# A change to a kernel

A Trainium2 kernel in Tile. Each change is traced through the code before it is run; then its result is given, and at the end why.

## The inputs

From the reference program:

~~~python
D_MODEL = 1024
BATCH = 1
SEQ = 2048
DEPTH = 1
CHUNK = 64
MIX_WIDTH = D_MODEL
RET_WIDTH = MIX_WIDTH // 2
RWKV_WIDTH = MIX_WIDTH - RET_WIDTH
RET_HEADS = 4
RET_HEAD_DIM = RET_WIDTH // RET_HEADS
RWKV_HEAD_DIM = 64
RWKV_HEADS = RWKV_WIDTH // RWKV_HEAD_DIM
DECAY_LORA = 64
AAA_LORA = 64
GATE_LORA = 128
RWKV_COLS = 3 * RWKV_WIDTH + DECAY_LORA + AAA_LORA + GATE_LORA
IN_COLS = 4 * RET_WIDTH + RWKV_COLS
N_GROUPS = 4
EXPERTS_PER_GROUP = 8
N_EXPERTS = N_GROUPS * EXPERTS_PER_GROUP
TOP_K = 2
D_EXPERT = 512
MOE_BLOCK = 128
ROPE_BASE = 10000.0
NORM_EPS = 1e-6
RET_GN_EPS = 1e-5
RWKV_GN_EPS = 64e-5
kernel_name = 'hymba_retnet_rwkv7_hiermoe_block'
_drawn_inputs = setup_inputs
def setup_inputs(seed: int = 0) -> dict:
    key = jax.random.key(seed)
    ks = jax.random.split(key, 24)
    L, D = DEPTH, D_MODEL
    nrm = lambda k, shape, s: jax.random.normal(k, shape, jnp.float32) * s
    return {
        'x': nrm(ks[0], (BATCH, SEQ, D), 1.0),
        'norm1_gain': 1.0 + nrm(ks[1], (L, D), 0.02),
        'w_in': nrm(ks[2], (L, D, IN_COLS), D ** -0.5),
        'ret_gn_gain': 1.0 + nrm(ks[3], (L, RET_WIDTH), 0.02),
        'rwkv_mu': jax.random.uniform(ks[4], (L, RWKV_COLS), jnp.float32),
        'rwkv_w0': nrm(ks[5], (L, RWKV_WIDTH), 0.5) + 0.5,
        'rwkv_w_up': nrm(ks[6], (L, DECAY_LORA, RWKV_WIDTH), 0.5 * DECAY_LORA ** -0.5),
        'rwkv_a0': nrm(ks[7], (L, RWKV_WIDTH), 0.5),
        'rwkv_a_up': nrm(ks[8], (L, AAA_LORA, RWKV_WIDTH), 0.5 * AAA_LORA ** -0.5),
        'rwkv_g_up': nrm(ks[9], (L, GATE_LORA, RWKV_WIDTH), GATE_LORA ** -0.5),
        'rwkv_k_k': 0.85 + nrm(ks[10], (L, RWKV_WIDTH), 0.05),
        'rwkv_k_a': 1.0 + nrm(ks[11], (L, RWKV_WIDTH), 0.05),
        'rwkv_r_k': nrm(ks[12], (L, RWKV_HEADS, RWKV_HEAD_DIM), 0.1),
        'rwkv_gn_gain': 1.0 + nrm(ks[13], (L, RWKV_WIDTH), 0.02),
        'w_out': nrm(ks[14], (L, MIX_WIDTH, D), MIX_WIDTH ** -0.5),
        'norm2_gain': 1.0 + nrm(ks[15], (L, D), 0.02),
        'w_route_group': nrm(ks[16], (L, D, N_GROUPS), D ** -0.5),
        'b_route_group': nrm(ks[17], (L, N_GROUPS), 0.01),
        'w_route_expert': nrm(ks[18], (L, D, N_EXPERTS), D ** -0.5),
        'b_route_expert': nrm(ks[19], (L, N_EXPERTS), 0.01),
        'w_gate': nrm(ks[20], (L, N_EXPERTS, D, D_EXPERT), D ** -0.5),
        'w_up': nrm(ks[21], (L, N_EXPERTS, D, D_EXPERT), D ** -0.5),
        'w_down': nrm(ks[22], (L, N_EXPERTS, D_EXPERT, D), D_EXPERT ** -0.5),
        'final_norm_gain': 1.0 + nrm(ks[23], (D,), 0.02),
    }
def setup_inputs(seed=0):
    import zlib
    import numpy as np
    out = dict(_drawn_inputs(seed))
    spreads = {}
    factors = {'ret_gn_gain': 13.111,
     'rwkv_k_k': 24.046,
     'rwkv_gn_gain': 14.589,
     'b_route_group': 24.42,
     'b_route_expert': 14.198,
     'final_norm_gain': 8.472,
     'norm2_gain': 4.261}
    for name, (base, spread) in spreads.items():
        noise = np.random.default_rng([zlib.crc32(name.encode()), seed]).standard_normal(out[name].shape)
        drawn = base * np.exp(spread * noise) if base else spread * noise
        out[name] = __import__('jax').numpy.asarray(drawn.astype(out[name].dtype))
    for name, factor in factors.items():
        out[name] = (out[name] * factor).astype(out[name].dtype)
    return out
~~~

## The kernel

This version passes the check below. Parts that the changes do not touch are left out, as marked.

~~~python
import math
from contextlib import ExitStack
import numpy as np
import concourse.bass as bass
import concourse.tile as tile
from concourse import mybir
F32 = mybir.dt.float32
F32R = mybir.dt.float32r
BF16 = mybir.dt.bfloat16
I32 = mybir.dt.int32
AF = mybir.ActivationFunctionType
ALU = mybir.AluOpType
AX = mybir.AxisListType
PSUM = bass.MemoryType.PSUM
DRAM = bass.MemoryType.DRAM
S = 2048
TS = 2176
D = 1024
G = 512
NG = S // G
SG = 256
C0 = math.exp(-0.5)
# ... lines 23 to 26 left out
PRI, PRW, PRF, PRC, PRO = 2000, 10000, 9000, 10000, 0
PB = (2,) * 6 + (1,) * 4
XPL = (1, 3, 5)
NAH = 0
# ... lines 31 to 34 left out
N2 = 16
def more(e):
# ... lines 37 to 42 stand in the diff
def _const_blob():
    p = np.arange(128)
    parts = []
    def add(name, a):
        a = np.asarray(a, np.float32).reshape(128, -1)
        off = sum(x.shape[1] for x in parts)
        CC[name] = (off, a.shape[1])
        parts.append(a)
    same = (p[:, None] // 64 == p[None, :] // 64).astype(np.float32)
    add("ident", np.eye(128))
    add("blk2", 2.0 * same)
# ... lines 54 to 56 left out
    g = 1.0 - np.exp2(-5.0 - np.arange(4, dtype=np.float64))
    lg = np.log(g)
# ... lines 59 to 63 left out
    for h in range(4):
        e = np.exp(lg[h] * np.abs(n - m))
        dm.append(np.where((m // 64) <= (n // 64), e, 0.0) * RSC)
    add("dmask", np.concatenate(dm, 1))
    add("qdec", np.stack([np.exp(lg[h] * (p + 1.0)) * RSC for h in range(4)], 1))
    add("kdec", np.stack([np.exp(lg[h] * (127.0 - p)) for h in range(4)], 1))
    return cst, np.ascontiguousarray(np.concatenate(parts, 1)), [float(x) for x in np.exp(lg * 128.0)]
# ... lines 71 to 77 left out
def _const_blob2():
    p = np.arange(128)
    off, parts = {}, []
    def add(name, a):
        a = np.asarray(a, np.float32)
        off[name] = (sum(x.shape[1] for x in parts), a.shape[1])
        parts.append(a)
    add("ident", np.eye(128))
# ... lines 86 to 88 left out
    row = lambda a: np.broadcast_to(np.asarray(a, np.float32)[None], (128, len(a)))
# ... lines 90 to 96 left out
def _rope_tables():
    half = 64
    inv = np.float32(10000.0) ** (-(np.arange(half, dtype=np.float32)) / np.float32(half))
    inv = (10000.0 ** (-np.arange(half, dtype=np.float64) / half)).astype(np.float32)
    ang = (np.arange(S, dtype=np.float32)[None, :] * inv[:, None]).astype(np.float32)
    c, s = np.cos(ang.astype(np.float64)), np.sin(ang.astype(np.float64))
    return (np.concatenate([c, c], 0).astype(np.float32), np.concatenate([s, -s], 0).astype(np.float32))
def build(tc, A, out, dbg=None, phases=3):
    nc = tc.nc
    V, SC, GP, PE, SY = nc.vector, nc.scalar, nc.gpsimd, nc.tensor, nc.sync
    es = ExitStack()
    dram = es.enter_context(tc.tile_pool(name="dram", bufs=1, space=DRAM))
    pf_d = dram.tile([22, 128, S], F32, name="pf_d")
# ... lines 110 to 114 left out
    nl_d = dram.tile([16, 32, 32, 32], F32, name="nl_d")
    xl_d = dram.tile([16, 32, 32, 32], F32, name="xl_d")
# ... lines 117 to 124 stand in the diff
        hx = pool.tile([128, n], F32, name=f"rs_h{n}", tag=f"rsh{n}")
        V.tensor_scalar(y.bitcast(I32), v.bitcast(I32), 1, None, op0=ALU.arith_shift_right)
        V.tensor_scalar(y.bitcast(I32), y.bitcast(I32), -1.0, float(0x5F3759DF), op0=ALU.mult, op1=ALU.add)
        V.tensor_scalar(hx, v, -0.5, None, op0=ALU.mult)
        for _ in range(3):
# ... lines 130 to 133 left out
    def split_w(hl, raw):
        SC.copy(hl[:, 0], raw)
        V.tensor_tensor(hl[:, 1], raw, hl[:, 0].bitcast(F32), op=ALU.subtract)
    def split_ps(ps, dst_h, dst_l):
        SC.copy(dst_h, ps)
        V.tensor_tensor(dst_l, ps, dst_h.bitcast(F32), op=ALU.subtract)
    rw, ga = ExitStack(), ExitStack()
    def opener(stack, side):
        return lambda n, b, **kw: stack.enter_context(tc.tile_pool(name=n, bufs=b, side=side, reuse_waits="tile", **kw))
    lp, gp = opener(rw, "left"), opener(ga, "right")
    tr, rp, sm, cp = lp("tr", 8), lp("rp", 1), lp("sm", 2), lp("cp", 1)
    pb, pr, py, pz = lp("pb", 2, space=PSUM), lp("pr", 1, space=PSUM), lp("py", 1, space=PSUM), lp("pz", 1, space=PSUM)
    gc, xp, ntp = gp("gc", 1), gp("xp", 1), gp("ntp", 1)
    wh, wr, ev, rk, rc = gp("wh", 3), gp("wr", 4), gp("ev", 3), gp("rk", 2), gp("rc", 4)
    pj, pkb = gp("pj", 2, space=PSUM), gp("pk", 1, space=PSUM)
    if True:
        cst = cp.tile([128, CST.shape[1]], F32, name="cst")
        SY.dma_start(cst, A["cst"])
        csg = gc.tile([128, CSG.shape[1]], F32, name="csg")
        SY.dma_start(csg, A["csg"])
# ... lines 154 to 156 left out
        ident, blk2, sel2, maskp = cc("ident"), cc("blk2"), cc("sel2"), cc("maskp")
        scanm, dmask, qdec, kdec = cc("scanm"), cc("dmask", csg), cc("qdec", csg), cc("kdec", csg)
        pcol = cp.tile([128, 42], F32, name="pcol")
        SY.dma_start(pcol, A["pcol"])
        def pcl(n, i):
            o, _ = PC[n]
# ... lines 163 to 178 left out
        SY.dma_start(lw, A["gup"])
        g1c = cp.tile([128, 8], F32, name="g1c")
        SY.dma_start(g1c, A["g1c"])
# ... lines 182 to 187 left out
        srt = gc.tile([128, 4, 128], F32, name="srt")
        V.memset(srt, 0.0)
        inv_ = [cp.tile([128, 4, 2, 128], F32, name=f"inv{i}") for i in range(2)]
        for b_ in inv_:
            GP.memset(b_, 0.0)
        mbd = cp.tile([128, 4, 128], F32, name="mbd")
        GP.memset(mbd, 0.0)
        wbd = cp.tile([128, 4, 128], F32, name="wbd")
        GP.memset(wbd, 0.0)
        def soon():
            return tc.high_priority(offset=PRI)
        def wchunk(src):
            raw = wr.tile([128, 512], F32, name="wraw")
            SY.dma_start(raw, src)
            hl = wh.tile([128, 2, 512], F32R, name="whl")
            with soon():
# ... lines 204 to 214 stand in the diff
                    mm(ps, wa, n[:, 1], False, False)
                    mm(ps, wb, n[:, 0], False, kh == 1 and k == 3)
            return ps
        def gemm_v(i, nT):
            ps = [pj.tile([128, 2, 256], F32, name="pj") for _ in range(2)]
            for kh in range(4):
# ... lines 221 to 226 stand in the diff
                            n = nT[kh * 2 + k]
                            mm(ps[q][:, z], n[:, 0, sl], wa, z + k + kh == 0, False)
                            mm(ps[q][:, z], n[:, 1, sl], wa, False, False)
                            mm(ps[q][:, z], n[:, 0, sl], wb, False, z == 1 and k == 1 and kh == 3)
            return ps
        XN = {}
        def norm_a(g):
            ss = sm.tile([128, 4, 2], F32, name="ss1")
            for tt in range(4):
                r0 = g * G + tt * 128
                if g == 0:
                    xr = ntp.tile([128, 2, 512], F32, name=f"nT{tt}")
                    SY.dma_start(xr.rearrange("p z c -> p (z c)"), A["x"][r0:r0 + 128, :])
                for hf in range(2):
                    if g == 0:
                        xt = xr[:, hf]
                    else:
                        xt = ev.tile([128, 512], F32, name="ev")
                        SY.dma_start(xt, A["x"][r0:r0 + 128, hf * 512:(hf + 1) * 512])
                    SC.activation(xt, xt, AF.Square, accum_out=ss[:, tt, hf:hf + 1])
            xs = []
            for k in range(8):
                xs.append(xp.tile([128, 512], F32, name=f"x{k}"))
                SY.dma_start(xs[k], A["xt"][k * 128:(k + 1) * 128, g * G:(g + 1) * G])
            v = sm.tile([128, 4], F32, name="v1")
            V.tensor_tensor(v, ss[:, :, 0], ss[:, :, 1], op=ALU.add)
# ... lines 253 to 259 stand in the diff
            rsb = ev.tile([128, 512], F32, name="ev")
# ... lines 261 to 269 stand in the diff
                nT.append(n)
            return nT
        def lora(g, fo):
            x2 = wh.tile([128, 2, 512], F32R, name="whl")
            lo, hi, W = slice(0, 64), slice(64, 128), {}
# ... lines 275 to 281 stand in the diff
                for z in range(2):
                    mm(ps, W[j][:, z, f * 128:(f + 1) * 128], x2[:, j], z == 0, z == 1)
                t = xp.tile([128, 512], F32, name=f"x{j * 4 + f}")
                SC.activation(t, ps, AF.Tanh, bias=(ha0 if j else hw0)[:, f:f + 1], scale=0.5)
# ... lines 286 to 298 stand in the diff
                                       op0=ALU.mult, op1=ALU.add)
                V.scalar_tensor_tensor(fo[:, 0:1], prevc[:, ti:ti + 1], pcl("mu", ti), fo[:, 0:1],
                                       op0=ALU.mult, op1=ALU.add)
                V.tensor_copy(prevc[:, ti:ti + 1], ps[:, 511:512])
                if ti == 12:
                    SC.activation(fo[0:64], fo[0:64], AF.Tanh)
                    fo12 = fo
                    continue
                elif ti == 13:
# ... lines 308 to 313 stand in the diff
            V.tensor_reduce(s1, y3, axis=AX.X, op=ALU.add)
            V.tensor_scalar(s1, s1, -1.0 / hd, None, op0=ALU.mult)
            GP.tensor_tensor(y3, y3, s1[:, :, None].to_broadcast([128, nh, hd]), op=ALU.add)
            SC.activation(sq, y, AF.Square)
            v1 = sm.tile([128, nh], F32, name=f"hv{nh}", tag=f"hv{nh}")
            V.tensor_reduce(v1, sq.rearrange("p (h d) -> p h d", h=nh), axis=AX.X, op=ALU.add)
            V.tensor_scalar(v1, v1, 1.0 / hd, eps, op0=ALU.mult, op1=ALU.add)
# ... lines 321 to 342 stand in the diff
            for i in range(4):
                SC.activation(f3(kkr)[:, i], f3(kt)[:, i], AF.Copy, scale=pcl("k_k", i))
                SC.activation(f3(kk2)[:, i], f3(kt)[:, i], AF.Square, scale=pcl("k_k", i))
            iw, wt = tmp(), sg_
            for i in range(4):
# ... lines 348 to 353 stand in the diff
            inv8 = sm.tile([128, 8], F32, name="inv8")
# ... lines 355 to 363 stand in the diff
            V.tensor_scalar(arv[:, :, 0:1], c8(kkr)[:, :, 0:1], -1.0, None, op0=ALU.mult)
            V.tensor_tensor(arv[:, :, 64:128], c8(rt), c8(wt), op=ALU.mult)
            V.tensor_copy(wc.rearrange("p f c -> p (f c)")[:, :, None], c8(wt)[:, :, 63:64])
            bk = tr.tile([128, 8, 128], F32, name="bk", bufs=1)
            V.tensor_tensor(inv, psi.rearrange("p f t -> p (f t)"), kkr, op=ALU.mult)
            V.scalar_tensor_tensor(inv, ta, 1.0, inv, op0=ALU.add, op1=ALU.mult)
            for h in range(2):
                hs = slice(h * 64, h * 64 + 64)
                V.tensor_tensor(bk[hs, :, h * 64:h * 64 + 64], c8(inv)[hs], c8(iw)[hs], op=ALU.mult)
            for i in range(4):
                SC.activation(f3(ta)[:, i], f3(ta)[:, i], AF.Identity, bias=oka[:, i:i + 1], scale=hka[:, i:i + 1])
            GP.tensor_tensor(kt, kt, ta, op=ALU.mult)
            for h in range(2):
                hs = slice(h * 64, h * 64 + 64)
# ... lines 378 to 389 stand in the diff
            for c in range(2):
# ... lines 391 to 396 stand in the diff
                    for h in range(2):
                        hs = slice(h * 64, h * 64 + 64)
                        mm(psp[h][:, q], bk[hs, i * 2 + q], ar[hs, i + q // 2, q % 2], q == 0, q == 3)
                for h in range(2):
                    for z in range(2):
# ... lines 402 to 411 stand in the diff
                    SY.dma_start(nl_d[u, b * 16 + h:b * 16 + 16:2].rearrange("l s t -> s l t"),
                                 pt[h * 64 + b * 32:h * 64 + b * 32 + 32, :, :, 0, b * 32:(b + 1) * 32]
                                 .rearrange("s f c t -> s (f c) t"))
            ln = rp.tile([128, 32, 32], F32, name="ln")
            xl = rp.tile([128, 8, 32], F32, name="xl")
            tm = rp.tile([128, 80], F32, name="tm")
            for q in range(4):
                SY.dma_start(ln[q * 32:(q + 1) * 32], nl_d[u])
            SY.dma_start(xl, A["xident"])
            for t in range(31):
                n, r = 31 - t, t // 4 + 1
                tv = tm[:, 0:r * n].rearrange("p (s n) -> p s n", n=n)
                GP.tensor_tensor(tv, xl[:, 0:r, t:t + 1].to_broadcast([128, r, n]),
                                ln[:, t:t + 1, t + 1:32].to_broadcast([128, r, n]), op=ALU.mult)
                GP.tensor_tensor(xl[:, 0:r, t + 1:32], xl[:, 0:r, t + 1:32], tv, op=ALU.add)
# ... lines 427 to 433 stand in the diff
                GP.tensor_copy(mbd[i * 32:(i + 1) * 32, :, i * 32:(i + 1) * 32], pt[i % 2 * 64:i % 2 * 64 + 32, :, i // 2, 0, 32:64])
            t1s = rp.tile([128, 4, 32], F32, name="t1s")
            t2s = rp.tile([128, 4, 32], F32, name="t2s")
            for f in range(4):
                SY.dma_start(t1s[f * 32:(f + 1) * 32], xl_d[u, f * 4:(f + 1) * 4].rearrange("i s t -> s i t"))
            SY.dma_start(t2s, xl_d[u, 16:32].rearrange("(f i) s t -> (i s) f t", f=4))
            for b in range(2):
                for h in range(2):
# ... lines 442 to 461 stand in the diff
            for c in range(2):
                psr = pr.tile([128, 8, 64], F32, name="psr")
                for f in range(4):
                    mm(psr[:, 2 * f:2 * f + 2], pt[:, f, c, 1], uv[:, c, f * 128:(f + 1) * 128], f == 0, False)
                for f in range(4):
                    mm(psr[:, 2 * f:2 * f + 2], ar[:, f, c], sbd[:, f], False, f == 3)
                rs_ = rp.tile([128, 4, 64], F32, name="rs_")
                pr4 = psr.rearrange("p (f h) v -> p f h v", h=2)
                V.tensor_copy(rs_[0:64], pr4[0:64, :, 0])
                SC.copy(rs_[64:128], pr4[0:64, :, 1])
# ... lines 472 to 483 stand in the diff
                for q in range(2):
# ... lines 485 to 518 stand in the diff
                with soon():
                    V.tensor_tensor(t1, ps, cs_t, op=ALU.mult)
                    V.tensor_tensor(t_2[0:64], ps[64:128], sn_t[64:128], op=ALU.mult)
# ... lines 522 to 561 stand in the diff
            V.tensor_copy(sb[:, 0], srt[:, h])
# ... lines 563 to 619 stand in the diff
    lp, kp, gp = opener(p2, "left"), opener(p2, "right"), opener(wo_, "right")
# ... lines 621 to 623 left out
    if True:
        ct = k2.tile([128, CST2.shape[1]], F32, name="ct")
        SY.dma_start(ct, A["cst2"])
        c2 = lambda n: ct[:, C2[n][0]:C2[n][0] + C2[n][1]]
        ident, tris, ones, tokv = c2("ident"), c2("tris"), c2("ones"), c2("tokv")
        i4, i8, i32, eoff = c2("i4"), c2("i8"), c2("i32"), c2("eoff")
        g2b = k2.tile([128, D], F32, name="g2b")
        SY.dma_start(g2b, A["g2"].broadcast_to([128, D]))
        wrt = k2.tile([128, 8, 36], F32, name="wrt")
        SY.dma_start(wrt, A["wr"])
        brt = k2.tile([128, 36], F32, name="brt")
        SY.dma_start(brt, A["br"].broadcast_to([128, 36]))
# ... lines 636 to 639 left out
        SY.dma_start(g2c, A["g2c"])
        V.tensor_tensor(wrt, wrt, g2c[:, :, None].to_broadcast([128, 8, 36]), op=ALU.mult)
        fill = hxp.tile([128, 2, TS // 16], F32, name="w4")
        GP.memset(fill[:, 1], 0.0)
        SY.dma_start(fill[:, 0], A["spare"])
        for z, d in enumerate((tab_d, tw_d)):
            for i in range(4):
                SY.dma_start(d.rearrange("(i p t) o -> i p (t o)", i=4, p=128)[i], fill[:, z])
        SY.dma_start(h_d[S:S + 128, :], A["x"][0:128, :])
        wo = [(wop7 if k == 7 else wop).tile([128, 2, 1024], F32R, name=f"wo{k}") for k in range(8)]
        for k in range(7, -1, -1):
            for hf in range(2):
                raw = mrp.tile([128, 512], F32, name="mraw")
                hs = slice(hf * 512, (hf + 1) * 512)
                SY.dma_start(raw, A["wout"][k][:, hs])
                split_w(wo[k][:, :, hs], raw)
        def w4(t):
            return rwp.tile([128, D], F32, name="raw") if t >= PRN else hxp.tile([128, D], F32, name="w4")
        def tile2(t):
            r0 = t * 128
            mT = []
            for z in range(1, -1, -1):
                raw = mrp.tile([128, 512], F32, name="mraw").rearrange("p (k t) -> p k t", k=4)
                SY.dma_start(raw, mx_d[z * 4:z * 4 + 4, :, r0:r0 + 128].rearrange("k p t -> p k t"))
# ... lines 664 to 667 left out
            SY.dma_start(hx, A["x"][r0:r0 + 128, :])
            ps = [accr.tile([128, 512], F32, name="acc") for _ in range(2)]
# ... lines 670 to 676 left out
            for n in range(2):
                ns = slice(n * 512, (n + 1) * 512)
                with soon():
                    V.tensor_tensor(hx[:, ns], ps[n], hx[:, ns], op=ALU.add)
            return hx
        def post(tiles):
            t0, n = tiles[0][0], len(tiles)
            ss = s2.tile([128, 2, 2], F32, name="ss")[:, 0:n]
            psl = tpp.tile([128, n, 36], F32, name="tp")
            for q, (t, hx) in enumerate(tiles):
                xT = []
                for hf in range(2):
                    ps = accl.tile([128, 4, 128], F32, name="acc") if t >= PRA else tpp.tile([128, 4, 128], F32, name="tp")
                    for k in range(4):
                        PE.transpose(ps[:, k], hx[:, (hf * 4 + k) * 128:(hf * 4 + k + 1) * 128], ident)
                    xT.append(xhp.tile([128, 4, 128], F32, name="xh"))
                    SC.copy(xT[hf], ps)
                for hf in range(2):
                    sq = xhp.tile([128, 512], BF16, name="sq", bufs=1)
# ... lines 696 to 699 left out
            def sm_(nm, *shape, dt=F32, **kw):
                return s2.tile([128, 2, *shape], dt, name=nm, **kw)[:, 0:n]
# ... lines 702 to 708 left out
            rs = rsqrt(s2, v, n, "n2")
            lg = sm_("lg", 36, bufs=1)
            V.tensor_tensor(lg, psl, over(rs, 36), op=ALU.mult)
            V.tensor_tensor(lg, lg, row(brt, 36), op=ALU.add)
# ... lines 713 to 722 left out
            gl = lg[:, :, 0:4]
            gm, goh = first(gl, 4, i4, "g")
            gob = goh[:, :, :, None].to_broadcast([128, n, 4, 8])
            ie = sm_("ie", 4, 8, bufs=1)
            V.tensor_tensor(ie, lg[:, :, 4:36].rearrange("p n (g j) -> p n g j", g=4), gob, op=ALU.mult)
# ... lines 728 to 735 left out
            oh = s2.tile([128, 2, 2, 32], F32, name="oh", bufs=1)[:, :, 0:n]
            for j, o in enumerate((oh1, oh2)):
                V.tensor_tensor(oh[:, j].rearrange("p n (g j) -> p n g j", g=4), gob,
                                o[:, :, None, :].to_broadcast([128, n, 4, 8]), op=ALU.mult)
            os_ = sm_("os", 32, bufs=1)
# ... lines 741 to 745 left out
            ps_ = sm_("ps", 32, bufs=1)
# ... lines 747 to 754 left out
            for q in range(n):
                for j in range(2):
                    GP.indirect_dma_start(out=tab_d, out_offset=bass.IndirectOffsetOnAxis(ap=si[:, j, q:q + 1], axis=0),
# ... lines 758 to 793 left out
        first.enter_context(tc.manual_schedule(engines={ET.DVE}))
        with tc.high_priority(offset=PRP):
# ... lines 796 to 805 left out
        def raw_load(e, w, c):
# ... lines 807 to 814 left out
            if LD:
                tc.add_manual_dep(ld.ins, LD.pop().ins.name, mybir.DependencyInfo(
# ... lines 817 to 848 left out
        V.tensor_tensor(base, base, eoff, op=ALU.subtract)
# ... lines 850 to 854 left out
        V.tensor_tensor(sq32, key, id32, op=ALU.mult)
# ... lines 856 to 881 left out
        ti = [placed(tb[b], I32, f"ti{b}") for b in range(2)]
# ... lines 883 to 908 left out
        def turn(e, hf):
# ... lines 910 to 913 left out
            hs = slice(hf * 4, hf * 4 + 4)
# ... lines 915 to 966 left out
        def rows64(ps, dst, w=None):
# ... lines 968 to 1047 left out
        with tc.manual_schedule(engines=MS):
# ... lines 1049 to 1135 left out
        t0 = 0
        for NB in FB:
# ... lines 1138 to 1146 left out
            rs = rsqrt(s2, ss, NB, "nf")
# ... lines 1148 to 1196 left out
~~~

## The check

Each version is built for the chip and then run in the instruction-level simulator with its race detector on. The run must end, and the outputs must be finite and agree with the reference within bounds. A version can fail by a data race, a semaphore race, a deadlock, NaN or inf, wrong values, a read of memory that it has not written, or a refusal by the build. The simulator fills memory that was never written with NaN and refuses most reads of bytes that still belong to an earlier tile. Tile gives a tile its slot at its first write; tiles of one tag take their slots in the order in which the code first writes them, while other ready work may be reordered; a deadlock over slots is found when the kernel is built.

## Change 1, to the kernel above

~~~diff
--- before.py
+++ after.py
@@ -37,6 +37,9 @@
     return e < 32 and e % 2 == 0
 PRP, PRQ, PRN, PRA, PRM, PRT = 2000, 7000, 8, 6, 0, 0
 RSC = 128.0 ** -0.5
+LAT = {"proj": 8, "load": 9, "pss": 3.5, "psi": 1.5, "bk": 11, "psp": 4.5, "pst": 1.5, "solve": 40, "i1": 1.5, "i2": 3, "inv": 3,
+       "c1": 2.5, "c2": 2.2, "c3": 3, "c4": 4.5, "hc": 14, "psn": 3.5, "head": 3, "r0": 2, "r1": 2.5, "r2": 4, "r3": 2, "r4": 15}
+PC_US = 66.0
 PC = {"mu": (0, 14), "w0": (14, 4), "a0": (18, 4), "k_k": (22, 4), "k_a": (26, 4), "r_k": (30, 4),
       "gn": (34, 4), "rgn": (38, 4)}
 CC = {}
@@ -117,8 +120,14 @@
     def mk(lab):
         if dbg is not None:
             dbg.setdefault("marks", []).append((lab, int(nc.get_next_instruction_name()[2:])))
+    NOW = [0.0]
     def mm(o, l, r, start=True, stop=True):
+        n = math.prod(r.shape[1:])
+        NOW[0] += max(0.107, n * 0.000443) if r.dtype == F32R else 2 * max(0.057 if r.shape[0] <= 64 else 0.107, n * 0.00088)
         PE.matmul(o, l, r, start=start, stop=stop)
+    def flip(o, i, ident_):
+        NOW[0] += 0.11
+        PE.transpose(o, i, ident_)
     def rsqrt(pool, v, n, tag):
         y = pool.tile([128, n], F32, name=f"rs_y{n}", tag=f"rsy{n}")
         t = pool.tile([128, n], F32, name=f"rs_t{n}", tag=f"rst{n}")
@@ -204,11 +213,17 @@
                 SC.copy(hl[:, 0], raw)
                 V.tensor_tensor(hl[:, 1], raw, hl[:, 0].bitcast(F32), op=ALU.subtract)
             return hl
+        AT, INF, LOCK = {}, 1e9, [None]
+        def done(*k):
+            AT[k] = NOW[0]
+        def after(lag, *keys):
+            return lambda: max(AT.get(k, INF) for k in keys) + lag
         def gemm_fm(i, nT):
             ps = pj.tile([128, 512], F32, name="pj")
             for kh in range(2):
                 hl = wchunk(A["win"][i, :, kh * 512:(kh + 1) * 512])
                 for k in range(4):
+                    yield
                     wa, wb = (hl[:, z, k * 128:(k + 1) * 128] for z in range(2))
                     n = nT[kh * 4 + k]
                     mm(ps, wa, n[:, 0], kh + k == 0, False)
@@ -221,6 +236,7 @@
                 hl = wchunk(A["wv"][i, kh // 2, :, (kh % 2) * 512:(kh % 2 + 1) * 512])
                 for q in range(2):
                     for z in range(2):
+                        yield
                         sl = slice((q * 2 + z) * 128, (q * 2 + z + 1) * 128)
                         for k in range(2):
                             wa, wb = (hl[:, y, k * 256:(k + 1) * 256] for y in range(2))
@@ -253,7 +269,7 @@
             V.tensor_scalar(v, v, 1.0 / D, 1e-6, op0=ALU.mult, op1=ALU.add)
             XN[g] = xs, rsqrt(sm, v, 4, "n1")
         def norm_b(g):
-            (xs, rs), nT = XN.pop(g), []
+            xs, rs = XN[g]
             ps = pj.tile([128, 512], F32, name="pj")
             for tt in range(4):
                 mm(ps[:, tt * 128:(tt + 1) * 128], rs[:, tt:tt + 1].to_broadcast([128, 128]), ident, tt == 0, tt == 3)
@@ -261,9 +277,13 @@
             with soon():
                 SC.copy(rsb, ps)
             for k in range(8):
+                with soon():
+                    (GP if k in XPL else V).tensor_tensor(xs[k], xs[k], rsb, op=ALU.mult)
+        def norm_c(g):
+            xs, nT = XN.pop(g)[0], []
+            for k in range(8):
                 n = ntp.tile([128, 2, 512], F32R, name=f"nT{k}")
                 with soon():
-                    (GP if k in XPL else V).tensor_tensor(xs[k], xs[k], rsb, op=ALU.mult)
                     SC.activation(n[:, 0], xs[k], AF.Copy, scale=g1c[:, k:k + 1])
                     V.scalar_tensor_tensor(n[:, 1], xs[k], g1c[:, k:k + 1], n[:, 0].bitcast(F32),
                                            op0=ALU.mult, op1=ALU.subtract)
@@ -275,7 +295,9 @@
             for j, (a, b) in enumerate(((lo, hi), (hi, lo))):
                 SC.copy(x2[a, j], fo[a])
                 V.tensor_tensor(x2[b, j], fo[a], x2[a, j].bitcast(F32), op=ALU.subtract)
-            def job(j, f):
+            for i in range(8):
+                yield
+                j, f = i // 4, i % 4
                 if f == 0:
                     W[j] = wchunk(A["lora"][j])
                 ps = pj.tile([128, 512], F32, name="pj")
@@ -286,13 +308,11 @@
                 if j == 0:
                     GP.tensor_scalar(t, t, 0.5, 0.5, op0=ALU.mult, op1=ALU.add)
                 SY.dma_start(pf_d[14 + j * 4 + f, :, g * G:(g + 1) * G], t)
-            for i in range(8):
-                job(i // 4, i % 4)
         def rwkv_proj(g, nT):
             for ti in (12, 13, 4, 5, 6, 7, 0, 1, 2, 3, 8, 9, 10, 11):
-                ps = gemm_fm(12 + ti, nT)
+                ps = yield from gemm_fm(12 + ti, nT)
                 if ti == LOS:
-                    lora(g, fo12)
+                    yield from lora(g, fo12)
                 fo = ev.tile([128, 512], F32, name="ev")
                 SC.activation(fo, ps, AF.Copy, scale=mu1[:, ti:ti + 1])
                 V.scalar_tensor_tensor(fo[:, 1:512], ps[:, 0:511], pcl("mu", ti), fo[:, 1:512],
@@ -308,6 +328,7 @@
                     SC.activation(fo, fo, AF.Tanh, scale=0.5)
                     GP.tensor_scalar(fo, fo, 0.5, 0.5, op0=ALU.mult, op1=ALU.add)
                 SY.dma_start(pf_d[ti, :, g * G:(g + 1) * G], fo)
+            done("proj", g)
         def head_center(y, nh, hd, eps, sq):
             y3 = y.rearrange("p (h d) -> p h d", h=nh)
             s1 = sm.tile([128, nh], F32, name=f"hs{nh}", tag=f"hs{nh}")
@@ -321,22 +342,14 @@
             rs = rsqrt(sm, v1, nh, "hn")
             GP.tensor_tensor(y3, y3, rs[:, :, None].to_broadcast([128, nh, hd]), op=ALU.mult)
         ST, FN = {}, {}
+        f3 = lambda x: x.rearrange("p (f t) -> p f t", f=4)
+        c8 = lambda x: x.rearrange("p (c t) -> p c t", t=64)
         def rwkv_prep(u):
             t0 = u * 128
-            mk(f'prep{u}')
-            ar = rp.tile([128, 4, 2, 128], F32, name="ar", bufs=2)
-            pt = rp.tile([128, 4, 2, 2, 128], F32, name="pt", bufs=2)
-            bkt = rp.tile([128, 2, 512], F32, name="bkt", bufs=2)
-            uv = rp.tile([128, 2, 512], F32, name="uv", bufs=2)
-            bon = rp.tile([128, 4, 128], F32, name="bon", bufs=3)
-            wc = rp.tile([128, 4, 2], F32, name="wc", bufs=2)
             def tmp(tag="tr", **kw):
                 return tr.tile([128, 512], F32, name=tag, tag=tag, **kw)
-            f3 = lambda x: x.rearrange("p (f t) -> p f t", f=4)
-            c8 = lambda x: x.rearrange("p (c t) -> p c t", t=64)
-            lg = tr.tile([128, 128], F32, name="lg", bufs=3)
+            yield lambda: AT.get(("proj", u // 4), INF) + LAT["proj"] if u % 4 == 0 else 0.0
             kt, sg_, ta, rt, vt = tmp(), tmp(), tmp(), tmp(), tmp()
-            SY.dma_start(lg, pf_d[13, :, t0:t0 + 128])
             for dst, b in ((kt, 4), (sg_, 14), (ta, 18), (rt, 0), (vt, 8)):
                 SY.dma_start(f3(dst), pf_d[b:b + 4, :, t0:t0 + 128].rearrange("f p t -> p f t"))
             kkr, kk2 = tmp(), tmp()
@@ -348,6 +361,8 @@
                 V.tensor_tensor_scan(f3(iw)[:, i], scanm, f3(sg_)[:, i], 0.0, op0=ALU.mult, op1=ALU.add)
             SC.activation(wt, iw, AF.Exp, scale=-C0)
             SC.activation(iw, iw, AF.Exp, scale=C0)
+            done("load", u)
+            yield after(LAT["load"], ("load", u))
             pss = pb.tile([128, 8], F32, name="pb")
             for i in range(4):
                 mm(pss, f3(kk2)[:, i], sel2[:, i * 8:(i + 1) * 8], i == 0, i == 3)
@@ -355,9 +370,20 @@
             V.tensor_scalar(inv8, pss, 2e-24, None, op0=ALU.max)
             V.reciprocal(inv8, inv8)
             SC.copy(kk2.rearrange("p (h x) -> p h x", x=64), inv8[:, :, None].to_broadcast([128, 8, 64]))
+            done("pss", u)
+            yield lambda: max(AT["pss", u] + LAT["pss"], AT.get(("chain", u - 2), INF if u > 1 else 0.0),
+                              AT.get(("fin", u - 3), INF if u > 2 else 0.0), PACE(u))
+            ar = rp.tile([128, 4, 2, 128], F32, name="ar", bufs=2)
+            pt = rp.tile([128, 4, 2, 2, 128], F32, name="pt", bufs=2)
+            bkt = rp.tile([128, 2, 512], F32, name="bkt", bufs=2)
+            uv = rp.tile([128, 2, 512], F32, name="uv", bufs=2)
+            bon = rp.tile([128, 4, 128], F32, name="bon", bufs=3)
+            wc = rp.tile([128, 4, 2], F32, name="wc", bufs=2)
+            lg = tr.tile([128, 128], F32, name="lg", bufs=3)
+            SY.dma_start(lg, pf_d[13, :, t0:t0 + 128])
             psi = pb.tile([128, 4, 128], F32, name="pb")
             for i in range(4):
-                PE.transpose(psi[:, i], f3(kk2)[:, i], ident)
+                flip(psi[:, i], f3(kk2)[:, i], ident)
             inv = kk2
             arv = ar.rearrange("p f c x -> p (f c) x")
             V.scalar_tensor_tensor(arv[:, :, 1:64], c8(kkr)[:, :, 1:64], -1.0, c8(wt)[:, :, 0:63], op0=ALU.mult, op1=ALU.mult)
@@ -378,12 +404,11 @@
                 V.tensor_tensor(bk[hs, :, 64 - h * 64:128 - h * 64], c8(kt)[hs], c8(iw)[hs], op=ALU.mult)
             for i in range(4):
                 V.scalar_tensor_tensor(f3(rt)[:, i], f3(rt)[:, i], hrk[:, i:i + 1], f3(kt)[:, i], op0=ALU.mult, op1=ALU.mult)
-            psb = pb.tile([128, 4, 128], F32, name="pb")
-            mm(psb.rearrange("p f t -> p (f t)"), blk2, rt)
-            V.tensor_tensor(bon, psb, f3(vt), op=ALU.mult)
+            done("psi", u)
+            yield after(LAT["psi"], ("psi", u))
             psv = pb.tile([128, 512], F32, name="pb")
             for i in range(4):
-                PE.transpose(psv[:, i * 128:(i + 1) * 128], f3(vt)[:, i], ident)
+                flip(psv[:, i * 128:(i + 1) * 128], f3(vt)[:, i], ident)
             uvh = uv.rearrange("p c (f h v) -> p c f h v", h=2, v=64)
             GP.memset(uvh[0:64, :, :, 0], 0.0)
             GP.memset(uvh[64:128, :, :, 1], 0.0)
@@ -391,6 +416,8 @@
                 pv = psv[c * 64:c * 64 + 64].rearrange("p (f h v) -> p f h v", h=2, v=64)
                 SC.copy(uvh[64:128, c, :, 0], pv[:, :, 0])
                 SC.copy(uvh[0:64, c, :, 1], pv[:, :, 1])
+            done("psv", u)
+            yield after(LAT["bk"], ("psi", u))
             for i in range(0, 4, 2):
                 psp = [pb.tile([128, 4, 128], F32, name="pb") for _ in range(2)]
                 for q in range(4):
@@ -402,10 +429,8 @@
                         zs = slice(z * 64, z * 64 + 64)
                         V.tensor_tensor(pt[zs, i:i + 2, :, z ^ h], psp[h][zs].rearrange("p (f c) x -> p f c x", f=2),
                                         maskp[zs, None, None, :].to_broadcast([64, 2, 2, 128]), op=ALU.mult)
-                pst = pb.tile([128, 2, 2, 128], F32, name="pb")
-                for q in range(4):
-                    PE.transpose(pst[:, q % 2, q // 2], bk[:, i * 2 + q], ident)
-                SC.copy(bkt[:, :, i * 128:(i + 2) * 128], pst.rearrange("p c f x -> p c (f x)"))
+                done("psp", u, i)
+                yield after(LAT["psp"], ("psp", u, i))
             mk(f'solve{u}')
             for b in range(2):
                 for h in range(2):
@@ -427,7 +452,20 @@
             for q in range(4):
                 SY.dma_start(xl_d[u].rearrange("l (r q) t -> q l r t", q=4)[q], xl[q * 32:(q + 1) * 32])
             ST[u] = (ar, pt, bkt, uv, bon, wc, lg)
+            done("solve", u)
+            for i in range(0, 4, 2):
+                pst = pb.tile([128, 2, 2, 128], F32, name="pb")
+                for q in range(4):
+                    flip(pst[:, q % 2, q // 2], bk[:, i * 2 + q], ident)
+                SC.copy(bkt[:, :, i * 128:(i + 2) * 128], pst.rearrange("p c f x -> p c (f x)"))
+                done("pst", u, i)
+                yield after(LAT["pst"], ("pst", u, i))
+            psb = pb.tile([128, 4, 128], F32, name="pb")
+            mm(psb.rearrange("p f t -> p (f t)"), blk2, rt)
+            V.tensor_tensor(bon, psb, f3(vt), op=ALU.mult)
+            done("prep", u)
         def rwkv_inv(u):
+            yield after(0.0, ("solve", u))
             mk(f'inv{u}')
             pt, tt = ST[u][1], inv_[u % 2]
             for i in range(4):
@@ -442,20 +480,29 @@
                     o = h * 64 + b * 32
                     SY.dma_start(tt.rearrange("p f c x -> p (f c) x")[o:o + 32, :, o:o + 32],
                                  xl_d[u, b * 16 + h:b * 16 + 16:2].rearrange("l s t -> s l t"))
+            yield lambda: INF if LOCK[0] else AT["solve", u] + LAT["solve"]
+            LOCK[0] = u
             ps = py.tile([128, 3, 4, 32], F32, name="psi")
-            PE.transpose(ps[:, 0].rearrange("p f x -> p (f x)"), t1s.rearrange("p f x -> p (f x)"), ident)
+            flip(ps[:, 0].rearrange("p f x -> p (f x)"), t1s.rearrange("p f x -> p (f x)"), ident)
             V.tensor_copy(t1s, ps[:, 0])
+            done("i1", u)
+            yield after(LAT["i1"], ("i1", u))
             for f in range(4):
                 mm(ps[:, 1, f], mbd[:, f], t1s[:, f], f == 0, f == 3)
             for i in range(4):
                 sl = slice(i * 32, (i + 1) * 32)
                 (V.tensor_copy if i % 2 else SC.copy)(wbd[sl, :, sl], ps[sl, 1])
+            done("i2", u)
+            yield after(LAT["i2"], ("i2", u))
             for f in range(4):
                 mm(ps[:, 2, f], wbd[:, f], t2s[:, f], f == 0, f == 3)
             for i in range(4):
                 c, o = i // 2, (i % 2) * 64
                 (V.tensor_copy if i % 2 else SC.copy)(tt[o:o + 32, :, c, o + 32:o + 64], ps[i * 32:(i + 1) * 32, 2])
+            LOCK[0] = None
+            done("inv", u)
         def rwkv_chain(u):
+            yield lambda: max(AT.get(("pst", u, 2), INF) + LAT["pst"], AT.get(("fin", u - 2), INF if u > 1 else 0.0))
             ar, pt, bkt, uv, bon, wc, lg = ST.pop(u)
             tt = inv_[u % 2]
             mk(f'chain{u}')
@@ -472,12 +519,16 @@
                 if c == 0:
                     yt = tr.tile([128, 512], F32, name="yt", bufs=2)
                 SC.copy(yt[c * 64:c * 64 + 64], psr[64:128].rearrange("p h v -> p (h v)"))
+                done("c1", u, c)
+                yield lambda: max(AT["c1", u, c] + LAT["c1"], AT.get(("inv", u), INF) + LAT["inv"])
                 psu = pz.tile([128, 4, 64], F32, name="psz")
                 for f in range(4):
                     mm(psu[:, f], tt[:, f, c], rs_[:, f], f == 0, f == 3)
                 u4 = uv[:, c].rearrange("p (f h v) -> p f h v", h=2, v=64)
                 V.tensor_copy(u4[0:64, :, 0], psu[0:64])
                 SC.copy(u4[64:128, :, 1], psu[64:128])
+                done("c2", u, c)
+                yield after(LAT["c2"], ("c2", u, c))
                 pss_ = pz.tile([128, 4, 128], F32, name="psz")
                 for f in range(4):
                     mm(pss_[:, f], bkt[:, c, f * 128:(f + 1) * 128], uv[:, c, f * 128:(f + 1) * 128], f == 0, f == 3)
@@ -485,34 +536,49 @@
                     ps_, cs = slice(q * 64, q * 64 + 64), slice(q * 64, q * 64 + 64)
                     V.tensor_tensor(sbd[ps_, :, cs], sbd[ps_, :, cs], pss_[ps_, :, cs], op=ALU.add)
                     V.tensor_tensor(sbd[ps_, :, cs], sbd[ps_, :, cs], wc[ps_, :, c:c + 1].to_broadcast([64, 4, 64]), op=ALU.mult)
-                psy = [q.tile([128, 4, 64], F32, name=n)[0:64] for q, n in ((pz, "psz"), (pr, "psr"))]
-                d4 = yt[c * 64:c * 64 + 64].rearrange("p (f h v) -> p f h v", h=2, v=64)
+                done("c3", u, c)
+                yield after(LAT["c3"], ("c3", u, c))
+                psy = pz.tile([128, 2, 4, 64], F32, name="psz")[0:64]
+                d4 = yt[c * 64:c * 64 + 64].rearrange("p (f h v) -> p h f v", h=2, v=64)
                 for f in range(4):
                     for h in range(2):
                         hs = slice(h * 64, h * 64 + 64)
-                        mm(psy[h][:, f], pt[hs, f, c, 0, 64:128], u4[hs, :, h][:, f], f == 0, f == 3)
-                for h in range(2):
-                    V.tensor_tensor(d4[:, :, h], d4[:, :, h], psy[h], op=ALU.add)
+                        mm(psy[:, h, f], pt[hs, f, c, 0, 64:128], u4[hs, :, h][:, f], f + h == 0, f + h == 4)
+                V.tensor_tensor(d4, d4, psy, op=ALU.add)
+                done("c4", u, c)
+                if c == 0:
+                    yield after(LAT["c4"], ("c3", u, c))
+            done("chain", u)
             FN[u] = (yt, bon, lg)
         def rwkv_fin(u):
+            yield lambda: max(AT.get(("chain", u), INF), AT.get(("prep", u), INF))
             t0 = u * 128
             yt, bon, lg = FN.pop(u)
-            f3 = lambda x: x.rearrange("p (f t) -> p f t", f=4)
             mk(f'fin{u}')
-            head_center(yt, 8, 64, 64e-5, py.tile([128, 512], F32, name="psi"))
+            head_center(yt, 8, 64, 64e-5, sm.tile([128, 512], F32, name="sqf", bufs=1))
+            done("hc", u)
+            yield lambda: INF if LOCK[0] is not None else AT["hc", u] + LAT["hc"]
             psn = py.tile([128, 4, 128], F32, name="psi")
             for f in range(4):
-                PE.transpose(psn[:, f], yt[:, f * 128:(f + 1) * 128], ident)
+                flip(psn[:, f], yt[:, f * 128:(f + 1) * 128], ident)
             mo = f3(yt)
             for f in range(4):
                 V.scalar_tensor_tensor(mo[:, f], psn[:, f], pcl("gn", f), bon[:, f], op0=ALU.mult, op1=ALU.add)
+            done("psn", u)
+            yield lambda: INF if LOCK[0] is not None else AT["psn", u] + LAT["psn"]
             psg = py.tile([128, 4, 128], F32, name="psi")
             for f in range(4):
                 mm(psg[:, f], lw[:, f * 128:(f + 1) * 128], lg, f == 0, f == 3)
             V.tensor_tensor(mo, mo, psg, op=ALU.mult)
             SY.dma_start(mx_d[4:8, :, t0:t0 + 128].rearrange("f p t -> p f t"), mo)
-        VT = {}
-        def ret_head(g, h, nT, cs_t, sn_t):
+            done("fin", u)
+        HQ = {}
+        def ret_group(g, nT):
+            vtm = None
+            cs_t = gc.tile([128, 512], F32, name="cs_t")
+            sn_t = gc.tile([128, 512], F32, name="sn_t")
+            SY.dma_start(cs_t, A["cos"][:, g * G:(g + 1) * G])
+            SY.dma_start(sn_t, A["sin"][:, g * G:(g + 1) * G])
             def rope(ps, nm):
                 t1 = rk.tile([128, 512], F32, name=nm)
                 t_2 = ev.tile([128, 512], F32, name="ev")
@@ -522,40 +588,52 @@
                     V.tensor_tensor(t_2[64:128], ps[0:64], sn_t[0:64], op=ALU.mult)
                 GP.tensor_tensor(t1, t1, t_2, op=ALU.add)
                 return t1
-            kT = rope(gemm_fm(4 + h, nT), "kT")
-            qT = rope(gemm_fm(h, nT), "qT")
-            gs = rk.tile([128, 512], F32, name="gs")
-            ps = gemm_fm(8 + h, nT)
-            with soon():
-                SC.activation(gs, ps, AF.Tanh, scale=0.5)
-                V.scalar_tensor_tensor(gs, gs, 1.0, ps, op0=ALU.add, op1=ALU.mult)
-            if h % 2 == 0:
-                vtm = gc.tile([128, 4, 256], F32, name="vtm")
-                ps = gemm_v(h // 2, nT)
+            for h in range(4):
+                j = g * 4 + h
+                if j > 1:
+                    yield after(0.0, ("core", j - 2))
+                kT = rope((yield from gemm_fm(4 + h, nT)), "kT")
+                qT = rope((yield from gemm_fm(h, nT)), "qT")
+                if h == 3 and g + 1 < NG:
+                    norm_b(g + 1)
+                gs = rk.tile([128, 512], F32, name="gs")
+                ps = yield from gemm_fm(8 + h, nT)
                 with soon():
-                    for q in range(2):
-                        SC.copy(vtm[:, 2 * q:2 * q + 2], ps[q])
-                VT[0] = vtm
-            mk(f'core{g}')
-            with tc.high_priority(offset=PRQ if g == NG - 1 else PRO):
-                core(g, h, kT, qT, gs, VT[0])
-            mk(f'ret{g}')
-        def core(g, h, kT, qT, gs, vtm):
-            pk = pj if (g, h) == (NG - 1, 3) else pkb
-            pkn = "pj" if pk is pj else "pk"
+                    SC.activation(gs, ps, AF.Tanh, scale=0.5)
+                    V.scalar_tensor_tensor(gs, gs, 1.0, ps, op0=ALU.add, op1=ALU.mult)
+                if h % 2 == 0:
+                    if j:
+                        yield after(0.0, ("core", j - 1))
+                    vtm = gc.tile([128, 4, 256], F32, name="vtm")
+                    ps = yield from gemm_v(h // 2, nT)
+                    with soon():
+                        for q in range(2):
+                            SC.copy(vtm[:, 2 * q:2 * q + 2], ps[q])
+                HQ[j] = kT, qT, gs, vtm
+                done("head", j)
+                if h == NAH and g + 1 < NG:
+                    norm_a(g + 1)
+        def core(j):
+            yield after(LAT["head"], ("head", j))
+            kT, qT, gs, vtm = HQ.pop(j)
+            g, h = j // 4, j % 4
             vs = slice((h % 2) * 128, (h % 2 + 1) * 128)
-            pst = pk.tile([128, 4, 128], F32, name=pkn)
+            pst = pkb.tile([128, 4, 128], F32, name="pk")
             for b in range(4):
-                PE.transpose(pst[:, b], kT[:, b * 128:(b + 1) * 128], ident)
+                flip(pst[:, b], kT[:, b * 128:(b + 1) * 128], ident)
             ktm = rc.tile([128, 4, 128], F32, name="rc")
             SC.activation(ktm, pst, AF.Copy, scale=kdec[:, h:h + 1])
-            pss = pk.tile([128, 4, 128], F32, name=pkn)
+            done("r", j, 0)
+            yield after(LAT["r0"], ("r", j, 0))
+            pss = pkb.tile([128, 4, 128], F32, name="pk")
             for b in range(4):
                 bs = slice(b * 128, (b + 1) * 128)
                 mm(pss[:, b], kT[:, bs], qT[:, bs], b == 0, b == 3)
             sT = rc.tile([128, 4, 128], F32, name="rc")
             V.tensor_tensor(sT, pss, dmask[:, None, h * 128:(h + 1) * 128].to_broadcast([128, 4, 128]), op=ALU.mult)
-            psk = pk.tile([128, 4, 128], F32, name=pkn)
+            done("r", j, 1)
+            yield after(LAT["r1"], ("r", j, 1))
+            psk = pkb.tile([128, 4, 128], F32, name="pk")
             for b in range(4):
                 mm(psk[:, b], ktm[:, b], vtm[:, b, vs], b == 0, b == 3)
             sb = rc.tile([128, 4, 128], F32, name="rc")
@@ -563,57 +641,62 @@
             for b in range(4):
                 dst = sb[:, b + 1] if b < 3 else srt[:, h]
                 V.scalar_tensor_tensor(dst, sb[:, b], G128[h], psk[:, b], op0=ALU.mult, op1=ALU.add)
-            psy = pk.tile([128, 512], F32, name=pkn)
+            done("r", j, 2)
+            yield after(LAT["r2"], ("r", j, 2))
+            psy = pkb.tile([128, 512], F32, name="pk")
             for b in range(4):
                 bs = slice(b * 128, (b + 1) * 128)
                 mm(psy[:, bs], qT[:, bs], sb[:, b], b == 0, b == 3)
             y = rc.tile([128, 512], F32, name="rc")
             SC.activation(y, psy, AF.Copy, scale=qdec[:, h:h + 1])
-            psy = pk.tile([128, 512], F32, name=pkn)
+            done("r", j, 3)
+            yield after(LAT["r3"], ("r", j, 3))
+            psy = pkb.tile([128, 512], F32, name="pk")
             for b in range(4):
                 mm(psy[:, b * 128:(b + 1) * 128], sT[:, b], vtm[:, b, vs], b == 0, b == 3)
             V.tensor_tensor(y, y, psy, op=ALU.add)
-            head_center(y, 4, 128, 1e-5, pk.tile([128, 512], F32, name=pkn))
-            psn = pk.tile([128, 512], F32, name=pkn)
+            head_center(y, 4, 128, 1e-5, pkb.tile([128, 512], F32, name="pk"))
+            done("r", j, 4)
+            yield after(LAT["r4"], ("r", j, 4))
+            psn = pkb.tile([128, 512], F32, name="pk")
             for b in range(4):
-                PE.transpose(psn[:, b * 128:(b + 1) * 128], y[:, b * 128:(b + 1) * 128], ident)
+                flip(psn[:, b * 128:(b + 1) * 128], y[:, b * 128:(b + 1) * 128], ident)
             mo = rc.tile([128, 512], F32, name="rc")
             V.scalar_tensor_tensor(mo, psn, hrg[:, h:h + 1], gs, op0=ALU.mult, op1=ALU.mult)
             SY.dma_start(mx_d[h, :, g * G:(g + 1) * G], mo)
-        norm_a(0)
-        for g in range(NG):
-            mk(f'norm{g}')
-            nT = norm_b(g)
-            mk(f'kproj{g}')
-            rwkv_proj(g, nT)
-            if g + 1 < NG and NAH < 0:
-                norm_a(g + 1)
-            u0 = 4 * g
-            for u in range(u0, u0 + 4):
-                with tc.high_priority(offset=PRW):
-                    rwkv_prep(u)
-                with tc.high_priority(offset=PRC):
-                    rwkv_inv(u)
-                if u >= 2:
-                    with tc.high_priority(offset=PRF):
-                        rwkv_fin(u - 2)
-                if u >= 1:
-                    with tc.high_priority(offset=PRC):
-                        rwkv_chain(u - 1)
-            if g == NG - 1:
-                with tc.high_priority(offset=PRC):
-                    rwkv_fin(4 * NG - 2)
-                    rwkv_chain(4 * NG - 1)
-                    rwkv_fin(4 * NG - 1)
-            mk(f'ret{g}')
-            cs_t = gc.tile([128, 512], F32, name="cs_t")
-            sn_t = gc.tile([128, 512], F32, name="sn_t")
-            SY.dma_start(cs_t, A["cos"][:, g * G:(g + 1) * G])
-            SY.dma_start(sn_t, A["sin"][:, g * G:(g + 1) * G])
-            for h in range(4):
-                ret_head(g, h, nT, cs_t, sn_t)
-                if h == NAH and g + 1 < NG:
-                    norm_a(g + 1)
+            done("core", j)
+        def projections():
+            norm_a(0)
+            norm_b(0)
+            for g in range(NG):
+                mk(f'norm{g}')
+                nT = norm_c(g)
+                mk(f'kproj{g}')
+                yield from rwkv_proj(g, nT)
+                mk(f'ret{g}')
+                yield from ret_group(g, nT)
+        NU = 4 * NG
+        def PACE(u):
+            return AT["proj", 0] + PC_US * u if u < NU - 4 else 0.0
+        def each(f, n):
+            for i in range(n):
+                yield from f(i)
+        streams = [(each(rwkv_chain, NU), PRC), (each(rwkv_inv, NU), PRC), (each(rwkv_prep, NU), PRW),
+                   (each(rwkv_fin, NU), PRF), (each(core, 4 * NG), PRO), (projections(), None)]
+        with tc.manual_schedule(engines={mybir.EngineType.PE}):
+            ready = [next(s) for s, _ in streams]
+            while any(s for s, _ in streams):
+                times = [(r() if callable(r) else 0.0 if s else INF) if s else INF for (s, _), r in zip(streams, ready)]
+                if min(times) >= INF:
+                    raise RuntimeError(f"no stream can go on: {AT}")
+                NOW[0] = max(NOW[0], min(times))
+                i = next(i for i, t in enumerate(times) if t <= NOW[0])
+                s, pri = streams[i]
+                with (tc.high_priority(offset=pri) if pri else ExitStack()):
+                    try:
+                        ready[i] = next(s)
+                    except StopIteration:
+                        streams[i] = (None, None)
     ga.close()
     rw.close()
     p2, wo_ = ExitStack(), ExitStack()
~~~

### Trace

1. The hunks, in order.
- `LAT`, `PC_US`, `NOW`, `mm`, `flip`, `AT`, `LOCK`, `done`, `after`: Python bookkeeping; the PE instructions are unchanged.
- `gemm_fm`, `gemm_v`, `lora`, `rwkv_proj`: become generators; tags `pj`, `whl`, `x*`, `ev`.
- `norm_b` splits; `norm_c` writes `nT{k}`.
- `rwkv_prep`: `ar`, `pt`, `bkt`, `uv`, `bon`, `wc`, `lg` are created later; `pst` and `psb` (tag `pb`) move behind the solve.
- `rwkv_inv`: `LOCK` around the `psi` tile of `py`.
- `rwkv_chain`: two `psy` tiles (`psz`, `psr`) become one `[128, 2, 4, 64]` tile in `pz`; new flags, one add.
- `rwkv_fin`: the square scratch moves from PSUM to the SBUF tile `sqf`.
- `ret_group`, `core`: separate streams; `core` always uses `pk`.
- Driver: six streams, traced inside `tc.manual_schedule(engines={mybir.EngineType.PE})`.

2. Can the driver raise "no stream can go on"? The waits are: prep(u) on proj(u//4), chain(u-2), fin(u-3); inv(u) on solve(u); chain(u) on `("pst", u, 2)`, fin(u-2), inv(u); fin(u) on chain(u), prep(u); core(j) on head j; projections on core j-2 or j-1. For u=0, 1 the defaults are 0.0. For u=5: prep needs chain 3 and fin 2, chain 3 needs fin 1 and inv 3. For u=15: chain 13, fin 12. Every edge points to a smaller index or an earlier stage. At j=2, `after(0.0, ("core", 1))` needs head 1, which is already recorded. `PACE` reads `AT["proj", 0]`, set before prep 0 passes its first yield. No cycle exists here.

3. `LOCK[0] = u` with u=0 is falsy in `INF if LOCK[0] else ...`. Only the inv stream sets the lock, and it evaluates that lambda after its own `LOCK[0] = None`. `rwkv_fin` tests `is not None`, which holds for 0. So `psn` and `psg` are never traced while inv's `ps` is open in the single `py` slot. In the other direction, `psn` is freed by four VectorE ops on `bon` and `yt`, traced before fin yields, so inv's `flip` waits only on earlier work.

4. Slot deadlock under a fixed PE order? A PE write must not need a slot whose last reader depends on a later PE instruction.
- `tr` (8 slots): `kt, sg_, ta, rt, vt, kkr, kk2, iw` are 8 tiles. `rt` and `vt` now live until `psb`, which is traced before prep(u+1) begins.
- `ar, pt, bkt, uv, wc` (2 slots): guarded by `("chain", u - 2)`. `bon`, `lg` (3 slots): `("fin", u - 3)`. `yt` (2): `("fin", u - 2)`.
- `kT, qT, gs` (2): core j-2. `vtm` (1): core j-1, and core j-2 precedes it in the same stream.
- `pj` (2): `norm_b`'s `ps` follows qT's tile, whose readers are `rope`'s VectorE ops.
- `rsy4` in `sm` (2): `norm_a`'s `rs` holds one slot from h=0 to h=3; core's `head_center` results use the other and are freed by a GpSimd op.
- `x{k}`: `lora(g+1)` writes after `norm_c(g+1)` has read; `nT{k}` is rewritten after all of group g's gemms are traced.
Each guard matches its buffer count.

5. Moved reads and new names. `lg` loads `pf_d[13]`, stored in `rwkv_proj` before `done("proj", g)`. `bkt` is complete at `("pst", u, 2)`, which chain awaits. `bon` is written before `done("prep", u)`, which fin awaits. `tt = inv_[u % 2]` is rewritten after solve(u), hence after chain(u-2), and is read only after `("inv", u)`. `sqf` is written by `SC.activation(sq, y, AF.Square)` and then reduced; SBUF is legal for both. It adds 2048 bytes per partition; the total cannot be formed from the printed lines. `norm_b` scales `xs` in place and `norm_c` applies `g1c`: the same arithmetic as before.

6. `psy`, shape and flags. 2·4·64 fp32 = 2048 bytes, exactly one bank. The output has 64 columns of lhsT (`64:128`), so partitions 0–63, quadrants 0 and 1. The trips of
`mm(psy[:, h, f], pt[hs, f, c, 0, 64:128], u4[hs, :, h][:, f], f + h == 0, f + h == 4)`:
- f=0, h=0: bytes 0–255, operands on partitions 0–63, start set.
- f=0, h=1: bytes 1024–1279, operands on partitions 64–127.
- f=1, h=0: bytes 256–511, partitions 0–63.
- f=3, h=1: bytes 1792–2047, partitions 64–127, stop set.
The first start clears the bits of the bank on both quadrants, and later writes to disjoint columns overwrite. `d4` is now `p h f v`, shape [64, 2, 4, 64], matching `psy`; the add takes one PSUM input. Executed one at a time, these values are right.

7. `psy`, concurrency. Do the h=0 and h=1 matmuls write the bank at once? The Trainium skill, page "TensorE: Matmul & The Clock Gate", states that the row tile comes from the start partition of the operands and that matmuls in distinct row groups run concurrently, starting a few ns apart. They start and end in program order, but that does not keep their writes apart in time. Here h=0 is row tile 0 and h=1 is row tile 64, alternating on every trip. The Trainium skill, page "PSUM — Partial Sum Buffer", states that different row tiles may not access one bank at the same time, that software must synchronise them, and that two such writes into one bank × quadrant raise the collision error. Both write quadrants 0–1 of the one `psz` bank; disjoint columns do not help, since the rule is by bank × quadrant.

8. Does anything separate them? The slices `psy[:, 0, f]` and `psy[:, 1, f]` are disjoint, so no data dependency joins them, and Tile gives two TensorE instructions on a bank queue order only. No `yield` lies inside the f/h loops, so no other stream's matmul is traced between them, and the manual schedule names PE. The old line gave each h its own tile, `((pz, "psz"), (pr, "psr"))`, hence its own bank; that separation is what the hunk removes. The conflict stands, first at chain(0), c=0, between (f=0, h=0) and (f=0, h=1).

9. Other matmuls with 64-row operands. `psp[h]` keeps one `pb` tile per h, two live tiles in two banks. In `psr`, `psu`, `pss_`, inv's `ps` and `core`, the printed operands carry no partition slice, so each bank has one row tile. The removed `pj` special case in `core` leaves six or seven successive `pk` tiles, each freed by ScalarE or VectorE readers traced before the next PE write.

10. Weighing. The trace-time driver terminates, the slot guards match the buffer counts, and every moved read has its writer. The extra 2 KiB of `sqf` and an unseen slot cycle under the manual PE order are possible build-time faults, but no printed line shows either. The merged `psy` tile places unordered writes from two row tiles in one bank and the same quadrants on every schedule, in the first chain step. The forecast is that the build succeeds and the race detector stops the run on this PSUM bank conflict.

Verdict before the run: it fails with a data race (chance of passing: 14 in 100).

### Result

The version failed with a data race.

~~~text
PsumBankConflict: PSUM bank conflict (core 0): PE WRITE(psz_2168) and the earlier PE WRITE(psz_2168) both use PSUM bank 4, partitions 0-31, and nothing orders them: the earlier instruction is PE instruction #882 and engine PE is only synchronized with PE instructions through #851. PSUM collision: two Tensor Engine matmuls from different row tiles (stationary operands at SBUF partitions 0 and 64, tiling mode 64x64) write the same PSUM bank quadrant (partitions 0-63 and 0-63) without ordering. The PE array runs different row tiles of one tiling mode concurrently; on trn2 this is NRT error 1004 (PSUM_COLLISION) at 4 or more fp32 columns per matmul and silently wrong sums at 1-2 columns.
Prior Instruction I-2169 :  PE Matmult wait:S[DVE_49]>=292 out=[dt.float32@psz_2168_set:[[512, 64], [1, 64]]] in=[dt.float32@uv_1119_set:[[1024, 64], [1, 64]], dt.float32@pt_1117_set+64:[[2048, 64], [1, 64]]] start_tensor_calc=True stop_tensor_calc=False tile_size=(64, 64) tile_position=(0, 0) 
Current Instruction I-2170 :  PE Matmult out=[dt.float32@psz_2168_set+256:[[512, 64], [1, 64]]] in=[dt.float32@uv_1119_set+65600:[[1024, 64], [1, 64]], dt.float32@pt_1117_set+131136:[[2048, 64], [1, 64]]] start_tensor_calc=False stop_tensor_calc=False tile_size=(64, 64) tile_position=(64, 0) 
~~~

## Trying a fix

Steps 7 and 8 found this fault: I-2169 (earlier, PE #882, tile_position (0, 0)) and I-2170 (offset +256, tile_position (64, 0)) are the f=0 trips for h=0 and h=1, both writing psz_2168. Each h needs its own bank; pr is free there.

~~~diff
--- before.py
+++ after.py
@@ -539,11 +539,12 @@
                 done("c3", u, c)
                 yield after(LAT["c3"], ("c3", u, c))
-                psy = pz.tile([128, 2, 4, 64], F32, name="psz")[0:64]
+                psy = [q.tile([128, 4, 64], F32, name=n)[0:64] for q, n in ((pz, "psz"), (pr, "psr"))]
                 d4 = yt[c * 64:c * 64 + 64].rearrange("p (f h v) -> p h f v", h=2, v=64)
                 for f in range(4):
                     for h in range(2):
                         hs = slice(h * 64, h * 64 + 64)
-                        mm(psy[:, h, f], pt[hs, f, c, 0, 64:128], u4[hs, :, h][:, f], f + h == 0, f + h == 4)
-                V.tensor_tensor(d4, d4, psy, op=ALU.add)
+                        mm(psy[h][:, f], pt[hs, f, c, 0, 64:128], u4[hs, :, h][:, f], f == 0, f == 3)
+                for h in range(2):
+                    V.tensor_tensor(d4[:, h], d4[:, h], psy[h], op=ALU.add)
                 done("c4", u, c)
                 if c == 0:
~~~

The two row tiles now write two live PSUM tiles, hence two banks, each with its own start. No bank is added: the pr slot's psr readers are traced at c1, before this PE write, and its next writer follows the adds. The shape of each add is [64, 4, 64] on both sides. The stop came in an early chain step, so a later race or wrong value may still be hidden, but the traced guards look sound. Chance of passing: 87 in 100.

The patched version passed the check.

The pass bears out the cure: the row tiles write separate banks, and the check found no further fault behind the first. No order is added between the matmuls. The patch gives up the merged `psy` tile and its single add, and the next `psr` tile must now also wait for the h=1 add. `psp` already keeps one tile per h, and no other printed place needs mending. The patched version was not run on a chip.

## Why change 1 failed

The rule comes from the Trainium skill, page "PSUM — Partial Sum Buffer": different row tiles may not access one bank at once, and software must synchronise them. Before the change the same loops were protected by one tile per h, two live tiles in two banks.

The fault is not only the simulator's: that page records error 1004 on trn2 at 4 or more fp32 columns per matmul, and these have 64.

The trace in hindsight. The forecast of the failure was right, and steps 7 and 8 decided it.

Step 8's "queue order only" and step 4's `rsy4` slot argument rested on builder behaviour; the message confirms the first. The build succeeded, which settles the doubts on `sqf` space and slot cycles; the patched version keeps both `sqf` and the manual PE order, and passes.

To carry over. When PSUM tiles are merged into one bank, check the start partitions of the operands of every matmul that writes it. Matmuls from different row tiles of one tiling mode that would write the same PSUM bank quadrant need separate banks or quadrants, or an explicit order, even with disjoint columns and correct start flags.
